# A change to a kernel

A Trainium2 kernel in raw Bass. Each change is traced through the code before it is run; then its result is given, and at the end why.

## The inputs

From the reference program:

~~~python
D_MODEL = 2048
BATCH = 1
SEQ = 256
DEPTH = 2
N_A_LAYERS = DEPTH // 2
N_B_LAYERS = DEPTH - N_A_LAYERS
HEAD_DIM = 128
ROT_DIM = HEAD_DIM // 4
ROPE_THETA = 500000.0
NORM_EPS = 1e-6
NEG_INF = -1e30
A_PATTERNS = ((128, 1), (512, 4), (2048, 16))
N_A_GROUPS = len(A_PATTERNS)
A_HEADS = 8
A_GROUP_WIDTH = A_HEADS * HEAD_DIM
A_QKV_WIDTH = N_A_GROUPS * 3 * A_GROUP_WIDTH
BAND_BLOCK = 128
B_HEADS = 8
B_QK_WIDTH = B_HEADS * 2 * HEAD_DIM
B_V_DIM = 2 * HEAD_DIM
B_V_WIDTH = B_HEADS * B_V_DIM
Q_BLOCK = 128
D_FF = 4 * D_MODEL
N_MOD = 6
kernel_name = "yoco_dilated_diffattn_adaln_trunk"
~~~

The reference program's inputs, by name, type and shape:

~~~text
x: float32 [1, 256, 2048]
c: float32 [1, 2048]
positions: int32 [1, 256]
ada_w: float32 [2, 2048, 12288]
ada_b: float32 [2, 12288]
norm_g: float32 [2, 2, 2048]
a_w_qkv: float32 [1, 2048, 9216]
a_q_gain: float32 [1, 3, 128]
a_k_gain: float32 [1, 3, 128]
a_w_o: float32 [1, 1024, 2048]
kv_ada_w: float32 [2048, 4096]
kv_ada_b: float32 [4096]
kv_norm_g: float32 [2048]
kv_w_k: float32 [2048, 2048]
kv_w_v: float32 [2048, 2048]
kv_k_gain: float32 [2, 128]
b_w_q: float32 [1, 2048, 2048]
b_q_gain: float32 [1, 2, 128]
b_lambda: float32 [1, 4, 128]
b_subln_g: float32 [1, 256]
b_w_o: float32 [1, 2048, 2048]
mlp_w1: float32 [2, 2048, 8192]
mlp_w2: float32 [2, 8192, 2048]
~~~

## The kernel

This version passes the check below. Parts that the changes do not touch are left out, as marked.

~~~python
import math
from contextlib import ExitStack
import numpy as np
import concourse.bass as bass
from concourse import mybir
P = 128
SEQ = 256
T = SEQ // P
D = 2048
KT = D // P
NC = 512
PK = 2
PIECES = KT // PK
SLOTS = 6
ADA_SLOTS = 2
HD = 128
# ... lines 17 to 26 left out
MAPS = 4
# ... lines 28 to 40 left out
    def up(self, k=1):
        self.n += k
        return self.n
# ... lines 44 to 47 left out
def cols(i, size):
    return slice(i * size, (i + 1) * size)
def after(*lists, first=0):
    return [(c, j) for c, js in enumerate(lists, first) for j in js]
FIRST_PIECES = 4
PE_TILES = (1, 1, 1, 1)
# ... lines 54 to 57 left out
DRAIN = 2
HOLD = 4
ADA_WO = after((0, 2), (0, 2), (0,), first=1)
ADA_ENTRY = after((5, 7))
# ... lines 62 to 70 stand in the diff
    with ctx:
        def sb(name, shape, dt=F32):
            return ctx.enter_context(nc.sbuf_tensor(name, shape, dt))
        sems = {}
# ... lines 75 to 83 left out
        acc = sb("acc", [P, D])
        gate = sb("gate", [P, 4, NC])
        xs = sb("xs", [P, T, D])
        work = sb("work", [P, 2 * D])
        hT_hi = sb("hT_hi", [P, KT, T * P], F32R)
# ... lines 89 to 101 left out
        modc = sb("modc", [P, 10, KT])
# ... lines 103 to 115 left out
        m8 = sb("m8", [P, 8])
        mn8 = sb("mn8", [P, 8])
        neg8 = sb("neg8", [P, 8])
        diff8 = sb("diff8", [P, 8])
        corr8 = sb("corr8", [P, 8])
        d8 = sb("d8", [P, 8])
        r8 = sb("r8", [P, 8])
# ... lines 123 to 127 left out
        lam = sb("lam", [P, 8])
# ... lines 129 to 135 left out
        marks = sb("marks", [P, PIECES])
# ... lines 137 to 142 left out
        qT = sb("qT", [P, 16, T * P])
        kT = sb("kT", [P, MAPS, T * P])
        vv = sb("vv", [P, T, NC])
        sm = sb("sm", [P, MAPS, 3 * P])
# ... lines 147 to 154 left out
        tr = [ctx.enter_context(nc.psum_tensor(f"tr{b}", [P, NC], F32)) for b in range(2)]
        sc = ctx.enter_context(nc.psum_tensor("sc", [P, NC], F32))
        ov = ctx.enter_context(nc.psum_tensor("ov", [P, NC], F32))
        sta = st_a[:, :].rearrange("p (t n) -> p t n", t=T)
        stb = st_b[:, :].rearrange("p (t n) -> p t n", t=T)
# ... lines 160 to 165 stand in the diff
        av = ada_in.rearrange("(n p) c -> n p c", p=P)
        raw_in = [sem(f"raw_in{s}") for s in range(SLOTS)]
        hi_done = sem("hi_done")
        lo_done = sem("lo_done")
# ... lines 170 to 172 left out
        ada_used = sem("ada_used")
# ... lines 174 to 176 left out
        tr_free = [sem(f"tr_free{b}") for b in range(2)]
        vec_full, col_full, row_full = sem("vec_full"), sem("col_full"), sem("row_full")
        hT_full, mid_full, qk_full, pt_full = sem("hT_full"), sem("mid_full"), sem("qk_full"), sem("pt_full")
        modulated = sem("modulated")
        hT_split = sem("hT_split")
        hi_part = sem("hi_part")
        sc_full, sc_free = sem("sc_full"), sem("sc_free")
# ... lines 184 to 189 left out
        smx_done, p_done, mix_done = sem("smx_done"), sem("p_done"), sem("mix_done")
        sub_rms, den_inv = sem("sub_rms"), sem("den_inv")
        mod_done, x_sq, x_sum = sem("mod_done"), sem("x_sq"), sem("x_sum")
# ... lines 193 to 219 left out
            def chunk(ch, pieces=PIECES, ada=()):
                for j in range(pieces):
                    weight_piece()
                    if (ch, j) in ada:
                        ada_piece()
# ... lines 225 to 287 left out
        def _(pe):
# ... lines 289 to 419 left out
                def step():
                    if quarter == 0:
                        n["ada"].up(KT)
                        pe.wait_ge(ada_used, n["ada"].n + ADA_SLOTS)
                    claim_tr(quarter % 2)
                    pe.matmul(tr[quarter % 2][:, :], ones[:, :], acc_rows[:, quarter, :], start=True,
                              stop=True).then_inc(row_full, 1)
# ... lines 427 to 435 left out
                def step():
                    if m == 0:
                        for b in range(2):
                            pe.wait_ge(tr_free[b], n[f"tr{b}"].n + 1)
                    pe.wait_ge(sc_free, n["sc"].up())
                    q, k = qT[:, q0 + m, :], kT[:, m, :]
                    pe.matmul(sc[:, 0:P], q[:, 0:P], k[:, 0:P], start=True, stop=True)
                    pe.matmul(sc[:, P:3 * P], q[:, P:2 * P], k[:, :], start=True, stop=True).then_inc(sc_full, 1)
                return step
            def p_transposes(i, m, ready, name):
                def step():
                    pe.wait_ge(ready, n[name].up())
                    claim_tr(i)
                    for c in range(3):
                        last = pe.transpose(tr[i][:, c * P:(c + 1) * P], sm[:, m, c * P:(c + 1) * P], ident[:, :])
                    last.then_inc(pt_full, 1)
# ... lines 452 to 462 left out
                def step():
                    pe.wait_ge(ov_free, n["ov"].up())
                    values_ready(par, back)
                    for i in range(2):
                        wait_pt(i)
                        last = pv(i, HD, 2 * HD * i, (2 * pair + i) * HD)
                    last.then_inc(ov_full, 1)
                return step
            def pv_head(h, back, later=0):
                def step():
                    pe.wait_ge(ov_free, n["ov"].up())
                    values_ready(1, back)
                    wait_pt(h, later)
                    pv(h, 2 * HD, 0, h * 2 * HD).then_inc(ov_full, 1)
# ... lines 477 to 485 left out
            def also(side, *others):
                side = {j: list(steps) for j, steps in side.items()}
                for other in others:
                    for j, steps in other.items():
                        side[j] = side.get(j, []) + list(steps)
                return side
# ... lines 492 to 588 left out
            side, ready = build(PIECES // 2, modulate=False, ahead=2, between=4)
# ... lines 590 to 595 left out
            def mlp(sums, gate_at):
                gemm_arrive(0)
                def block(number, last=False):
                    first = [n["tr0"].n, n["tr1"].n]
                    def hidden(par):
                        def step():
                            pe.wait_ge(read_out[par], n[f"ro{par}"].n + 1)
                            for kp in range(2):
                                claim_tr(kp)
                                pair_transposes(
                                    kp, lambda k, t: stb[:, t, (PK * kp + k) * P:(PK * kp + k + 1) * P]
                                ).then_inc(mid_full, 1)
                        return step
                    def mid_ready(j):
                        late = 2 if number == 0 and j >= 2 * (gate_at + 1) else 0
                        pe.wait_ge(tr_free[j % 2], first[j % 2] + j // 2 + 2 + late)
# ... lines 612 to 622 left out
                    else:
                        gemm(1, PIECES, mid_hi, mid_lo, side=sides[6])
                        gemm(0, *h)
                block(0)
                for number in (1, 2):
                    block(number)
                block(3, True)
            mlp(True, 1)
# ... lines 631 to 638 stand in the diff
                sums = {1: halves(sum_rows, 1), 3: halves(sum_columns, 1)}.get(u, {})
                gemm(0, *h, side=also(scores_, sums))
                last_unit = attn_b(3 * MAPS, 0)
                early = {5: last_unit[0][0], 6: last_unit[0][1], 7: last_unit[0][2]} if u == 3 else {}
                gemm(1, *h, side=also(values_, qk, early))
            pe.wait_ge(ov_free, n["ov"].n + 1)
            scores_, values_ = last_unit
            scores_[3][0]()
            side, ready = build(source=lambda kt, t: head_out[:, kt // 2, t, (kt % 2) * P:(kt % 2 + 1) * P],
                                modulate=False, between=1)
            def last_pair():
                pe.wait_ge(ov_free, n["ov"].n + 1)
# ... lines 651 to 658 left out
        def _(act):
            n = Counts()
            def split():
# ... lines 662 to 664 left out
                act.activation(w_hi[:, s, :], w_raw[:, s, :], ACT.Copy).then_inc(hi_done, 1)
            def chunk(pieces, side=None):
                for j in range(pieces + 1):
                    for step in (side or {}).get(j, ()):
                        step()
                    if j < pieces:
                        split()
            def ended(back):
                act.wait_ge(mm_done, n["w"].n + SLOTS - back)
            def chained(ins):
                ins.then_inc(seq_a, 1)
                act.wait_ge(seq_a, n["seq"].up())
            def qk_stats(par, back=4, places=None):
                def step():
# ... lines 679 to 686 left out
                    act.activation(rms[:, :], ssq[:, :], ACT.Sqrt, bias=eps_t[:, :], scale=1.0 / HD).then_inc(rms_done, 1)
                return step
            def qk_scale(par):
                def step():
                    act.wait_ge(rstd_done, n["rstd"].up())
                    act.wait_ge(qk_full, n["qk"].n)
# ... lines 693 to 701 left out
            def move_tile0(dst, first, kinds=1):
                def step():
                    n["qk"].up(2)
                    act.wait_ge(qk_full, n["qk"].n - 1)
                    source = tr[0][:, :].rearrange("p (m n) -> p m n", m=MAPS)
                    for c in range(kinds):
                        last = act.activation(dst[:, c::kinds, 0:P], source[:, c::kinds, :], ACT.Copy,
                                              scale=gain_cols[:, first + c:first + c + 1])
                    last.then_inc(tr_free[0], 1)
                return step
            def values(par, back=4):
                def step():
                    ended(back)
# ... lines 715 to 726 stand in the diff
                                       accum_out=d8[:, 2 * m + 1:2 * m + 2]).then_inc(p_done, 1)
                return step
            def move_pt():
                n["pt"].up(2)
                act.wait_ge(pt_full, n["pt"].n - 1)
                act.activation(pT[:, 0, :], tr[0][:, 0:3 * P], ACT.Copy).then_inc(tr_free[0], 1)
            def sub_stats():
                act.wait_ge(ov_full, n["ov"].up())
                act.activation(st_b[:, 0:2 * HD], ov[:, 0:2 * HD], ACT.Square, accum_out=ssv[:, 0:1])
                chained(act.activation(st_b[:, 2 * HD:4 * HD], ov[:, 2 * HD:4 * HD], ACT.Square, accum_out=ssv[:, 1:2]))
                act.activation(rmsv[:, :], ssv[:, :], ACT.Sqrt, bias=eps_t[:, :],
                               scale=1.0 / (2 * HD)).then_inc(sub_rms, 1)
# ... lines 739 to 746 left out
                def step():
                    act.wait_ge(x_done, n["x"].up())
                    squares(c)
                return step
            def root():
                act.wait_ge(x_sum, n["xs"].up())
                act.activation(rmsx[:, :], sumx[:, :], ACT.Sqrt, bias=eps_t[:, :], scale=1.0 / D).then_inc(x_rms, 1)
            def first_values():
                ended(7)
                act.activation(vv[:, 0, :], sc[:, :], ACT.Copy).then_inc(sc_free, 1)
                act.activation(vv[:, 1, :], ov[:, :], ACT.Copy).then_inc(ov_free, 1)
            def high(j, sections, first=False):
                bank = tr[0 if first else j % 2]
                def step():
# ... lines 761 to 763 left out
                    act.wait_ge(hT_full, n["hT"].n)
                    source = bank[:, :]
                    if sections:
                        if j == 0 or first:
                            act.wait_ge(mod_done, n["mod"].up())
                        if n["modulated"].n >= 2:
                            act.wait_ge(hT_split, n["modulated"].n - 1)
                        for k in range(PK):
                            g_col, s_col = (modc[:, x, PK * j + k:PK * j + k + 1] for x in sections)
                            part = slice(k * T * P, (k + 1) * T * P)
                            last = act.activation(stb[:, j % 2, part], bank[:, part], ACT.Identity, bias=s_col,
                                                  scale=g_col)
                        last.then_inc(modulated, 1)
                        act.wait_ge(modulated, n["modulated"].up())
                        source = stb[:, j % 2, :]
# ... lines 779 to 784 stand in the diff
                def step():
                    ready = (x_half, x_done)[t]
                    act.wait_ge(ready, n[("half", "x")[t]].up())
                    act.wait_ge(x_sq, n["sq"].n)
                    act.activation((sc, ov)[t][:, :], xs[:, t, cols(3, NC)], ACT.Square,
                                   accum_out=ssx[:, t, 3:4]).then_inc(x_sq_last, 1)
# ... lines 791 to 793 left out
                    act.activation(rmsx[:, t:t + 1], ssx[:, t, 3:4], ACT.Sqrt, bias=partx[:, t:t + 1],
                                   scale=1.0 / D).then_inc(x_rms, 1)
                return step
            def high_unit(u, sections):
                t, quad = divmod(u, 2)
                def step():
                    if u == 0:
                        act.wait_ge(mod_done, n["mod"].up())
                    act.wait_ge(hT_full, n["hT"].up())
                    act.wait_ge(hT_split, n["modulated"].n - 2 * u + 2 * max(u - 1, 0))
                    for j in (2 * quad, 2 * quad + 1):
                        for k in range(PK):
                            part = cols(PK * (j % 2) + k, P)
                            g_col, s_col = (modc[:, x, PK * j + k:PK * j + k + 1] for x in sections)
                            last = act.activation(stb[:, u % 2, part], tr[u % 2][:, part], ACT.Identity, bias=s_col,
                                                  scale=g_col)
                        last.then_inc(modulated, 1)
                        act.wait_ge(modulated, n["modulated"].up())
                        act.activation(hT_hi[:, PK * j:PK * (j + 1), cols(t, P)],
                                       stb[:, u % 2, cols(j % 2, PK * P)].rearrange("p (k n) -> p k n", k=PK),
                                       ACT.Copy).then_inc(hi_part, 1)
                return step
            def arrive(before, sections):
# ... lines 817 to 827 stand in the diff
            act.wait_ge(vec_done, 1)
            act.activation(c_act[:, :], vec[:, V_C, :], ACT.Exp, scale=-1.0).then_inc(c_exp, 1)
            act.wait_ge(x_in_done, 16)
            for c in range(4):
# ... lines 832 to 834 left out
            act.activation(lam[:, 2:4], lam[:, 0:2], ACT.Exp).then_inc(lam_exp, 1)
# ... lines 836 to 845 left out
            q4, k4 = qT[:, 0:MAPS, :], kT[:, :, :]
# ... lines 847 to 852 left out
            def group(g, last):
                if g:
                    chunk(PIECES, {4: [qk_stats(0), move_pt], 5: [qk_scale(0)], 6: [move_pt], 8: [move_tile0(q4, g)]})
                    chunk(PIECES, {4: [qk_stats(1)], 5: [qk_scale(1)], 8: [move_tile0(k4, GROUPS + g)]})
                    chunk(PIECES, {4: [values(0)]})
# ... lines 858 to 872 stand in the diff
            def mlp(final, sections):
                chunk(PIECES, arrive([squares_of(2)], sections))
                def block(last=False):
                    def relu(par):
                        def step():
                            ended(4)
                            for t in range(T):
                                last = act.activation(sta[:, t, :], main[par][t][:, :], ACT.Relu)
                            last.then_inc(relu_done, 1)
                        return step
                    def mid(c):
                        def step():
                            for kp in range(2):
                                act.wait_ge(mid_full, n["mid"].up())
                                kt = 4 * c + PK * kp
                                act.activation(mid_hi[:, kt:kt + PK, :],
                                               tr[kp][:, :].rearrange("p (k n) -> p k n", k=PK),
                                               ACT.Copy).then_inc(hi_part, 1)
# ... lines 891 to 901 left out
                    block()
                block(True)
            mlp(False, (S_SCALE_M0, S_SHIFT_M0))
            for ch in range(4):
# ... lines 906 to 923 stand in the diff
            mlp(True, (S_SCALE_M1, S_SHIFT_M1))
        @block.vector
        def _(dve):
            n = Counts()
            def chained(ins):
                ins.then_inc(seq_v, 1)
                dve.wait_ge(seq_v, n["seq"].up())
            def split():
# ... lines 932 to 936 left out
            def ada_piece(kt, total=acc):
# ... lines 938 to 944 left out
                else:
                    dve.wait_ge(ada_used, a - 1 + ADA_SLOTS)
                    ins = dve.scalar_tensor_tensor(out=total[:, :], in0=piece, scalar=c_act[:, kt:kt + 1],
                                                   in1=total[:, :], op0=ALU.mult, op1=ALU.add)
                ins.then_inc(ada_used, 1)
            def first_ada(j, a):
# ... lines 951 to 954 left out
                tiles = FIRST_PIECES - PE_TILES[a]
                for k in range(tiles):
# ... lines 957 to 959 left out
                    else:
                        if k == 0:
                            dve.wait_ge(ada_used, ADA_SLOTS + i)
                        ins = dve.scalar_tensor_tensor(out=total, in0=piece, scalar=c, in1=total,
# ... lines 964 to 986 left out
                def step():
                    dve.wait_ge(col_full, n["col"].up())
                    dve.tensor_reduce(sums[:, quarter * 4:(quarter + 1) * 4],
                                      tr[quarter % 2][:, :].rearrange("p (k n) -> p k n", k=4),
                                      mybir.AxisListType.X, ALU.add).then_inc(tr_free[quarter % 2], 1)
                return step
            def add_columns(at, signal=None):
                def step():
                    settled()
                    ins = dve.tensor_tensor(modc[:, at, :], modc[:, at, :], sums[:, :], ALU.add)
                    if signal:
                        ins.then_inc(signal, 1)
                return step
            def add_mixed_columns(i):
                def step():
                    settled()
                    dst = modc[:, S_SHIFT_T1:S_SHIFT_T1 + MIXED, cols(i, 4)]
                    dve.tensor_tensor(dst, dst, sums[:, :].rearrange("p (s k) -> p s k", s=MIXED), ALU.add)
# ... lines 1005 to 1007 left out
                def step():
                    if quarter == 0:
                        dve.wait_ge(gate_bias, n["gate"].up(16))
                    dve.wait_ge(row_full, n["row"].up())
                    dve.tensor_tensor(gate[:, quarter, :], tr[quarter % 2][:, :], gate[:, quarter, :],
                                      ALU.add).then_inc(tr_free[quarter % 2], 1)
# ... lines 1014 to 1017 left out
            def invert_rms():
                dve.wait_ge(rms_done, n["rms"].up())
                dve.reciprocal(rstd[:, :], rms[:, :]).then_inc(rstd_done, 1)
            def rope(first, kinds=1):
                def step():
# ... lines 1023 to 1032 left out
                    dve.tensor_tensor(rotary, rot[:, 0], rot[:, 1], ALU.add).then_inc(roped, 1)
                return step
            def move_tile1(dst, first, kinds=1):
                def step():
                    dve.wait_ge(qk_full, n["qk"].up(2))
                    source = tr[1][:, :].rearrange("p (m n) -> p m n", m=MAPS)
                    for c in range(kinds):
                        last = dve.tensor_scalar(dst[:, c::kinds, P:2 * P], source[:, c::kinds, :],
                                                 gain_cols[:, first + c:first + c + 1], None, ALU.mult)
                    last.then_inc(tr_free[1], 1)
                return step
            def mask_scores(m, mask):
                def step():
                    dve.wait_ge(sc_full, n["sc"].up())
                    dve.memset(scratch[:, :], 0.0)
                    for t, c in ((0, slice(0, P)), (1, slice(P, 3 * P))):
                        last = dve.tensor_tensor_reduce(sm[:, m, c], sc[:, c], mask[:, c], SCALE, NEG, ALU.add,
                                                        ALU.max, m8[:, 2 * m + t:2 * m + t + 1])
                    last.then_inc(sc_free, 1)
                return step
            def running_max(quad):
                def step():
                    dve.wait_ge(sc_free, n["sc"].n + 1)
                    chained(dve.tensor_tensor(mn8[:, :], m8[:, :], m_old[:, quad, :], ALU.max))
                    dve.tensor_scalar(neg8[:, :], mn8[:, :], -1.0, None, ALU.mult)
# ... lines 1058 to 1066 stand in the diff
            def merge(quad, pair):
                def step():
                    dve.wait_ge(ov_full, n["ov"].up())
                    if pair == 1:
                        chained(dve.tensor_tensor(den[:, quad, :], den[:, quad, :], corr8[:, :], ALU.mult))
                        dve.tensor_tensor(den[:, quad, :], den[:, quad, :], d8[:, :], ALU.add)
                    for i in range(2):
                        for t in range(T):
                            m = 2 * pair + i
                            o = group_out[:, quad * MAPS + m, t, :]
                            last = dve.scalar_tensor_tensor(
                                out=o, in0=o, scalar=corr8[:, 2 * m + t:2 * m + t + 1],
# ... lines 1079 to 1099 stand in the diff
                    chained(dve.reciprocal(rstdv[:, :], rmsv[:, :]))
                    chained(dve.tensor_scalar(rstdv[:, :], rstdv[:, :], 1.0 - LAM_INIT, None, ALU.mult))
                    for t in range(T):
                        last = dve.scalar_tensor_tensor(
                            out=head_out[:, head, t, :], in0=ov[:, t * 2 * HD:(t + 1) * 2 * HD],
                            scalar=rstdv[:, t:t + 1], in1=subg[:, :], op0=ALU.mult, op1=ALU.mult)
                    last.then_inc(ov_free, 1)
                return step
            def low(j, source, done):
# ... lines 1109 to 1130 stand in the diff
                    low(j, tr[j % 2][:, :], tr_free[j % 2])
                return step
            def sum_x():
                dve.wait_ge(x_sq, n["sq"].up(4))
                chained(dve.tensor_tensor(pairx[:, :, :], ssx[:, :, 0:2], ssx[:, :, 2:4], ALU.add))
                dve.tensor_tensor(sumx[:, :], pairx[:, :, 0], pairx[:, :, 1], ALU.add).then_inc(x_sum, 1)
            def sum_part():
# ... lines 1138 to 1140 left out
                dve.tensor_scalar(partx[:, :], sumx[:, :], 1.0 / D, EPS, ALU.mult, ALU.add).then_inc(x_sum, 1)
            def tile_recip(t):
                def step():
                    dve.wait_ge(x_rms, n["xr"].up())
                    dve.reciprocal(rstdx[:, t:t + 1], rmsx[:, t:t + 1]).then_inc(x_rstd, 1)
                    dve.wait_ge(x_rstd, n["xr"].n)
                return step
            def stage_unit(u):
                t, quad = divmod(u, 2)
                def step():
                    dve.wait_ge(hT_full, n["hT"].n + u - 1)
# ... lines 1152 to 1163 stand in the diff
                                          stb[:, u % 2, cols(j % 2, PK * P)].rearrange("p (k n) -> p k n", k=PK),
                                          part.bitcast(F32), ALU.subtract).then_inc(hT_split, 1)
                return step
            def leave(t, back=0):
                def step():
                    if t == 0:
                        dve.wait_ge(tile_done, n["tile"].up())
                    else:
                        ended(back)
                    settled()
                    scaled_y = dve.tensor_tensor(sta[:, t, :], main[1][t][:, :], gate[:, 3, :], ALU.mult)
                    chained(scaled_y)
                    if t == 1:
                        dve.sem_inc(read_out[1], 1)
# ... lines 1178 to 1184 stand in the diff
                    dve.scalar_tensor_tensor(out=scale, in0=scale, scalar=1.0, in1=vec[:, V_G + g, :],
# ... lines 1186 to 1196 stand in the diff
                dve.reciprocal(rstdx[:, :], rmsx[:, :]).then_inc(x_rstd, 1)
            def ended(back):
                dve.wait_ge(mm_done, n["w"].n + SLOTS - back)
            def update(c, back=4):
                def step():
                    ended(back)
# ... lines 1203 to 1226 left out
            dve.tensor_scalar(residue[:, :], residue_i[:, :], 0.0, NEG, ALU.is_gt, ALU.mult).then_inc(residue_done, 1)
            dve.wait_ge(vec_full, 1)
            dve.tensor_copy(vec[:, :, :].rearrange("p a b -> p (a b)"), tr[0][:, 0:96]).then_inc(tr_free[0], 1)
            dve.wait_ge(tr_free[0], 2)
# ... lines 1231 to 1234 left out
            dve.tensor_tensor(c_act[:, :], c_act[:, :], vec[:, V_C, :], ALU.mult).then_inc(c_ready, 1)
# ... lines 1236 to 1281 left out
                def step():
                    settled()
                    dve.reciprocal(rden[:, quad * 8:(quad + 1) * 8], den[:, quad, :]).then_inc(den_inv, 1)
# ... lines 1285 to 1313 left out
            lows = [low_of_heads(j) for j in range(PIECES)]
# ... lines 1315 to 1320 left out
            def mlp(sections, g, ada, first_ada, kt0, gate_at):
# ... lines 1322 to 1324 left out
                    def step():
                        dve.wait_ge(relu_done, n["relu"].up())
                        for t in range(T):
                            last = dve.scalar_tensor_tensor(out=stb[:, t, :], in0=main[par][t][:, :], scalar=0.0,
                                                            in1=sta[:, t, :], op0=ALU.max, op1=ALU.mult)
                        last.then_inc(read_out[par], 1)
                    return step
                def mid(c):
                    def step():
                        for kp in range(2):
                            dve.wait_ge(mid_full, n["mid"].up())
                            dve.wait_ge(hi_part, n["hi"].up())
                            kt = 4 * c + PK * kp
                            dve.tensor_tensor(mid_lo[:, kt:kt + PK, :],
                                              tr[kp][:, :].rearrange("p (k n) -> p k n", k=PK),
                                              mid_hi[:, kt:kt + PK, :].bitcast(F32),
                                              ALU.subtract).then_inc(tr_free[kp], 1)
                    return step
                def block(i, last=False):
                    sides = [{4: [square(1 - c % 2)], 7: [mid(c - 1)]} for c in range(1, 5)]
                    sides += [{4: [update(c)]} for c in range(3)]
                    first = i == 0
# ... lines 1347 to 1350 left out
                    for c in range(7):
                        chunk(c, PIECES, sides[c], first_ada if first else ada, kt0 if first else 0)
                    if not last:
                        chunk(7, PIECES, {4: [update(3)]})
                for i in range(4):
                    block(i, i == 3)
            mlp((S_SCALE_M0, S_SHIFT_M0), 1, ADA_MLP, ADA_GATE + ADA_FIRST, DRAIN + len(ADA_WO), 2)
# ... lines 1358 to 1378 stand in the diff
                if u == 3:
                    side[6] += all_sums[0:2]
# ... lines 1381 to 1390 stand in the diff
            section_chunk(11, {4: [update(2)], 5: all_sums[0:2], 6: [*all_sums[2:4], add_columns(S_SHIFT_M1)]})
            mlp((S_SCALE_M1, S_SHIFT_M1), 3, (), ADA_GATE_B, 0, 4)
            leave(0)()
            leave(1)()
        @block.gpsimd
        def _(pool):
            n = Counts()
            def chained(ins):
                ins.then_inc(seq_g, 1)
                pool.wait_ge(seq_g, n["seq"].up())
            def stage(pairs, source):
                for j in pairs:
                    if n["hT"].n > 1:
                        pool.wait_ge(hT_full, n["hT"].n - 1)
                    n["hT"].up()
                    for dst, src, scale in source(j, stx[:, j % 2, :]):
                        last = pool.tensor_scalar(dst, src, scale, 1.0, ALU.mult, ALU.mult)
                    last.then_inc(staged, 1)
            def x_rows(j, dst):
# ... lines 1410 to 1440 left out
            for quad in range(2):
                pool.wait_ge(den_inv, quad + 1)
                stage(range(2 * quad, 2 * quad + 2), head_rows)
            def arrive(updates):
                for t in range(T):
                    n["hT"].up(2)
                    pool.wait_ge(x_rstd, updates + t)
                    pool.wait_ge(hT_full, n["hT"].n - 2)
                    pool.tensor_scalar(stx[:, 1, :], xs[:, t, cols(1, NC)], rstdx[:, t:t + 1], 1.0, ALU.mult,
                                       ALU.mult).then_inc(staged, 1)
# ... lines 1451 to 1457 stand in the diff
    from concourse import bacc
    from concourse.bass_utils import run_bass_kernel_spmd
    f = {k: np.asarray(v) for k, v in inputs.items()}
# ... lines 1461 to 1467 left out
    first = [np.concatenate([w[:, cols(j, PK * P)] for w in ada[0:2]], axis=1) for j in range(PIECES)]
    ada[0:2] = [w.reshape(FIRST_PIECES, KT // FIRST_PIECES, P, NC).transpose(0, 2, 1, 3).reshape(-1, D) for w in first]
    bias = [b for _, b in order]
# ... lines 1471 to 1477 left out
        for quad in range(2):
# ... lines 1479 to 1508 left out
    for name, a in arrays.items():
        args.append(nc.dram_tensor(name, a.shape, mybir.dt.from_np(a.dtype), kind="ExternalInput").ap())
    args.append(nc.dram_tensor("out", (SEQ, D), F32, kind="ExternalOutput").ap())
# ... lines 1512 to 1514 left out
~~~

## The check

Each version is built for the chip and then run in the instruction-level simulator with its race detector on. The run must end, and the outputs must be finite and agree with the reference within bounds. A version can fail by a data race, a semaphore race, a deadlock, NaN or inf, wrong values, a read of memory that it has not written, or a refusal by the build. The simulator fills memory that was never written with NaN and refuses most reads of bytes that still belong to an earlier tile.

## Change 1, to the kernel above

~~~diff
--- before.py
+++ after.py
@@ -62,9 +62,9 @@
 ADA_GATE = after((1, 3, 5, 7), (0, 2, 4))
 ADA_FIRST = after((3, 5, 7), (1, 4, 7), (0, 2, 5), (0, 2, 5), (0, 1, 2, 4), first=2)
 ADA_MLP = after((1, 5), (1, 5), (1, 5), (1, 5), (1, 5), (0, 2, 5), (0, 2, 4))
-ADA_Q = after((), (0, 5, 7), (0, 5, 7), (0, 5, 7), (7,), (0, 5, 7), (0, 1, 2))
-ADA_K = after((7,), (0, 1, 5, 7), (0, 2, 5, 7), (0, 1, 5, 7), (0, 1, 2), first=2)
-ADA_V = after((7,), (0, 3, 5, 7), (0, 2, 7), (5, 6, 7), (0, 3, 5, 6, 7), first=6)
+ADA_Q = after((), (0, 5, 7), (0, 5, 7), (0, 5, 7), (0, 3, 6), (0, 5, 7), (0,))
+ADA_K = after((5, 6), (3, 5, 6, 7), (0, 2, 5, 6), (3, 5, 6, 7), (0, 1), first=2)
+ADA_V = after((7,), (3, 5, 6, 7), (0, 2, 7), (5, 6, 7), (0, 3, 5, 6, 7), first=6)
 ADA_GATE_B = after((0, 2, 5, 7), (0, 2, 5, 7), (0, 3, 6), (0, 2, 4))
 def trunk(nc, x_in, vecs_in, pos_in, gain_rot_in, gain_cols_in, subg_in, lamb_in, ada_in, bias_cols_in, bias_rows_in, w_in, out):
     ctx = ExitStack()
@@ -160,6 +160,7 @@
         stx = st_x[:, :].rearrange("p (t n) -> p t n", t=T)
         gate_flat = gate[:, :, :].rearrange("p n c -> p (n c)")
         acc_rows = acc[:, :].rearrange("p (n c) -> p n c", c=NC)
+        xnT = work[:, :].rearrange("p (k n) -> p k n", n=T * P)
         group_out = work[:, 0:D].rearrange("p (h t e) -> p h t e", t=T, e=HD)
         head_out = work[:, :].rearrange("p (h t e) -> p h t e", t=T, e=2 * HD)
         wv = w_in.rearrange("(n p) c -> n p c", p=P)
@@ -631,8 +632,9 @@
             gemm_arrive(0)
             for ch in range(1, 4):
                 gemm(ch % 2, *h, side=qk)
-            side, ready = build()
-            gemm(0, *h, side=also(side, {5: [qk_transposes]}), ready=ready)
+            kept_split = n["split"].n
+            n["split"].up(PIECES)
+            gemm(0, *h, side=qk, ready=lambda j: pe.wait_ge(hT_split, kept_split + j + 1))
             gemm(1, *h, side=qk)
             for u in range(1, 4):
                 scores_, values_ = attn_b((u - 1) * MAPS, 1)
@@ -715,12 +717,20 @@
                     act.activation(vv[:, 0, :], main[par][0][:, :], ACT.Copy)
                     act.activation(vv[:, 1, :], main[par][1][:, :], ACT.Copy).then_inc(read_out[par], 1)
                 return step
-            def exps(running):
+            def exps():
                 def step():
                     act.wait_ge(smx_done, n["smx"].up())
-                    if running:
-                        act.activation(corr8[:, :], diff8[:, :], ACT.Exp)
+                    act.activation(corr8[:, :], diff8[:, :], ACT.Exp)
                     for m in range(MAPS):
+                        act.activation(sm[:, m, 0:P], sm[:, m, 0:P], ACT.Exp, bias=neg8[:, 2 * m:2 * m + 1],
+                                       accum_out=d8[:, 2 * m:2 * m + 1])
+                        act.activation(sm[:, m, P:3 * P], sm[:, m, P:3 * P], ACT.Exp, bias=neg8[:, 2 * m + 1:2 * m + 2],
+                                       accum_out=d8[:, 2 * m + 1:2 * m + 2]).then_inc(p_done, 1)
+                return step
+            def exps_of(head):
+                def step():
+                    act.wait_ge(smx_done, n["smx"].up())
+                    for m in (2 * head, 2 * head + 1):
                         act.activation(sm[:, m, 0:P], sm[:, m, 0:P], ACT.Exp, bias=neg8[:, 2 * m:2 * m + 1],
                                        accum_out=d8[:, 2 * m:2 * m + 1])
                         act.activation(sm[:, m, P:3 * P], sm[:, m, P:3 * P], ACT.Exp, bias=neg8[:, 2 * m + 1:2 * m + 2],
@@ -779,6 +789,22 @@
                     act.activation(hT_hi[:, PK * j:PK * (j + 1), :].rearrange("p k n -> p (k n)"), source,
                                    ACT.Copy).then_inc(hi_part, 1)
                 return step
+            def kept_high(j, sections):
+                def step():
+                    if j == 0:
+                        act.wait_ge(mod_done, n["mod"].up())
+                    ended(PIECES)
+                    act.wait_ge(hT_split, n["modulated"].n - 1)
+                    for k in range(PK):
+                        kt = PK * j + k
+                        g_col, s_col = (modc[:, x, kt:kt + 1] for x in sections)
+                        last = act.activation(stb[:, j % 2, cols(k, T * P)], xnT[:, kt, :], ACT.Identity, bias=s_col,
+                                              scale=g_col)
+                    last.then_inc(modulated, 1)
+                    act.wait_ge(modulated, n["modulated"].up())
+                    act.activation(hT_hi[:, PK * j:PK * (j + 1), :].rearrange("p k n -> p (k n)"), stb[:, j % 2, :],
+                                   ACT.Copy).then_inc(hi_part, 1)
+                return step
             def load_sqrt():
                 act.activation(scratch_a[:, :], eps_t[:, :], ACT.Sqrt)
             def tile_root(t):
@@ -817,11 +843,6 @@
                 units = [high_unit(u, sections) for u in range(2 * T)]
                 side = {2: [load_sqrt, *before, tile_root(0), units[0]], 3: [units[1], tile_root(1)], 4: units[2:4]}
                 for j in range(HOLD, PIECES):
-                    side[j + 1] = [high(j, sections)]
-                return side
-            def entry(before, sections=None, pairs=PIECES):
-                side = {4: list(before) + [high(j, sections) for j in range(4)]}
-                for j in range(4, pairs):
                     side[j + 1] = [high(j, sections)]
                 return side
             act.wait_ge(eps_set, 1)
@@ -858,15 +879,15 @@
                 else:
                     chunk(PIECES, {3: [qk_stats(1, 5), qk_scale(1)], 5: [move_tile0(q4, g), qk_stats(0, 6)],
                                    6: [qk_scale(0)], 7: [first_values], 8: [move_tile0(k4, GROUPS + g)]})
-                chunk(PIECES, {4: [qk_stats(1)], 5: [qk_scale(1)], 8: [move_tile0(q4, g), exps(True)]})
+                chunk(PIECES, {4: [qk_stats(1)], 5: [qk_scale(1)], 8: [move_tile0(q4, g), exps()]})
                 chunk(PIECES, {4: [qk_stats(0), move_pt], 5: [qk_scale(0)], 6: [move_pt],
                                8: [move_tile0(k4, GROUPS + g)]})
                 if not last:
-                    chunk(PIECES, {4: [values(1)], 8: [exps(True)]})
+                    chunk(PIECES, {4: [values(1)], 8: [exps()]})
             for g in range(GROUPS):
                 group(g, g == GROUPS - 1)
             heads = [high(j, None) for j in range(PIECES)]
-            chunk(PIECES // 2, {4: [*heads[0:2], values(1), exps(True), move_pt, move_pt, *heads[2:4]]})
+            chunk(PIECES // 2, {4: [*heads[0:2], values(1), exps(), move_pt, move_pt, *heads[2:4]]})
             chunk(PIECES // 2)
             for c in range(2):
                 chunk(PIECES // 2, {4: [squares_of(c)]})
@@ -906,18 +927,18 @@
                 chunk(PIECES, {4: [qk_stats(1 - ch % 2)], 5: [qk_scale(1 - ch % 2)],
                                8: [move_tile0(qT[:, (ch - 1) * MAPS:ch * MAPS, :], 8, 2)]} if ch
                       else arrive([], (S_SCALE_T1, S_SHIFT_T1)))
-            side = entry([], (S_SCALE_KV, S_SHIFT_KV))
-            side[6].append(qk_stats(1, 6, (sc, ov)))
-            side[7].append(qk_scale(1))
+            side = {j + 1: [kept_high(j, (S_SCALE_KV, S_SHIFT_KV))] for j in range(PIECES)}
+            side[4].append(qk_stats(1, places=(sc, ov)))
+            side[5].append(qk_scale(1))
+            side[8].append(move_tile0(qT[:, 3 * MAPS:4 * MAPS, :], 8, 2))
             chunk(PIECES, side)
             n["ov"].up(4 * GROUPS)
-            chunk(PIECES, {2: [move_tile0(qT[:, 3 * MAPS:4 * MAPS, :], 8, 2)], 4: [qk_stats(0)], 5: [qk_scale(0)],
-                           8: [move_tile0(k4, 6, 2)]})
+            chunk(PIECES, {4: [qk_stats(0)], 5: [qk_scale(0)], 8: [move_tile0(k4, 6, 2)]})
             for u in range(1, 4):
-                chunk(PIECES, {4: [values(1)], 8: [exps(False)]})
+                chunk(PIECES, {4: [values(1)], 7: [exps_of(0)], 8: [exps_of(1)]})
                 chunk(PIECES, {4: [qk_stats(0), move_pt], 5: [qk_scale(0)], 6: [sub_stats],
                                8: [move_tile0(k4, 6, 2), sub_stats]})
-            chunk(PIECES, {4: [*heads[0:4], values(1), exps(False)], 5: [heads[4]], 6: [heads[5]], 8: [move_pt]})
+            chunk(PIECES, {4: [*heads[0:4], values(1), exps_of(0), exps_of(1)], 5: [heads[4]], 6: [heads[5]], 8: [move_pt]})
             chunk(PIECES, {1: [sub_stats], 2: [heads[6], sub_stats], 3: [heads[7]]})
             for c in range(2):
                 chunk(PIECES, {4: [squares_of(c)]})
@@ -1058,9 +1079,12 @@
                     chained(dve.tensor_tensor(diff8[:, :], m_old[:, quad, :], mn8[:, :], ALU.subtract))
                     dve.tensor_copy(m_old[:, quad, :], mn8[:, :]).then_inc(smx_done, 1)
                 return step
-            def negate_max():
-                dve.wait_ge(sc_free, n["sc"].n + 1)
-                dve.tensor_scalar(neg8[:, :], m8[:, :], -1.0, None, ALU.mult).then_inc(smx_done, 1)
+            def negate_max(head):
+                def step():
+                    dve.wait_ge(sc_free, n["sc"].n + 1)
+                    dve.tensor_scalar(neg8[:, cols(head, 4)], m8[:, cols(head, 4)], -1.0, None,
+                                      ALU.mult).then_inc(smx_done, 1)
+                return step
             def move_pt():
                 dve.wait_ge(pt_full, n["pt"].up(2))
                 dve.tensor_copy(pT[:, 1, :], tr[1][:, 0:3 * P]).then_inc(tr_free[1], 1)
@@ -1079,21 +1103,22 @@
                                 in1=ov[:, (i * T + t) * HD:(i * T + t + 1) * HD], op0=ALU.mult, op1=ALU.add)
                     last.then_inc(ov_free, 1)
                 return step
-            def mix():
-                dve.wait_ge(p_done, n["p"].up(MAPS))
-                chained(dve.reciprocal(r8[:, :], d8[:, :]))
-                r = r8[:, :].rearrange("p (h c t) -> p h c t", c=2, t=T)
-                chained(dve.tensor_scalar(r[:, :, 1, :], r[:, :, 1, :], lam[:, 5:6], None, ALU.mult))
-                tiles = [(h, t, slice(0, P) if t == 0 else slice(P, 3 * P)) for h in range(2) for t in range(T)]
-                for h, t, c in tiles:
-                    last = dve.tensor_scalar(sm[:, 2 * h, c], sm[:, 2 * h, c], r[:, h, 0, t:t + 1], None, ALU.mult)
-                chained(last)
-                for h, t, c in tiles:
-                    last = dve.scalar_tensor_tensor(out=sm[:, 2 * h, c], in0=sm[:, 2 * h + 1, c],
-                                                    scalar=r[:, h, 1, t:t + 1], in1=sm[:, 2 * h, c],
-                                                    op0=ALU.mult, op1=ALU.add)
-                    if t == 1:
-                        last.then_inc(mix_done, 1)
+            def mix(h):
+                def step():
+                    dve.wait_ge(p_done, n["p"].up(2))
+                    chained(dve.reciprocal(r8[:, cols(h, 4)], d8[:, cols(h, 4)]))
+                    r = r8[:, cols(h, 4)].rearrange("p (c t) -> p c t", t=T)
+                    tiles = [(t, slice(0, P) if t == 0 else slice(P, 3 * P)) for t in range(T)]
+                    dve.tensor_scalar(r[:, 1, :], r[:, 1, :], lam[:, 5:6], None, ALU.mult)
+                    for t, c in tiles:
+                        last = dve.tensor_scalar(sm[:, 2 * h, c], sm[:, 2 * h, c], r[:, 0, t:t + 1], None, ALU.mult)
+                    chained(last)
+                    for t, c in tiles:
+                        last = dve.scalar_tensor_tensor(out=sm[:, 2 * h, c], in0=sm[:, 2 * h + 1, c],
+                                                        scalar=r[:, 1, t:t + 1], in1=sm[:, 2 * h, c],
+                                                        op0=ALU.mult, op1=ALU.add)
+                    last.then_inc(mix_done, 1)
+                return step
             def sub_norm(head):
                 def step():
                     dve.wait_ge(sub_rms, n["sub"].up())
@@ -1109,22 +1134,34 @@
                 dve.tensor_tensor(hT_lo[:, PK * j:PK * (j + 1), :].rearrange("p k n -> p (k n)"), source,
                                   hT_hi[:, PK * j:PK * (j + 1), :].rearrange("p k n -> p (k n)").bitcast(F32),
                                   ALU.subtract).then_inc(done, 1)
-            def pair(j, first=False):
+            def pair(j, first=False, keep=False):
                 def step():
                     dve.wait_ge(hi_part, n["hi"].up())
-                    dve.memset(marks[:, j:j + 1], 0.0).then_inc(tr_free[0 if first else j % 2], 1)
+                    if not keep:
+                        dve.memset(marks[:, j:j + 1], 0.0).then_inc(tr_free[0 if first else j % 2], 1)
                     low(j, stb[:, j % 2, :], hT_split)
-                return step
-            def entry(before, sections, g):
-                def start():
+                    if keep:
+                        dve.tensor_copy(xnT[:, PK * j:PK * (j + 1), :].rearrange("p k n -> p (k n)"),
+                                        tr[j % 2][:, :]).then_inc(tr_free[j % 2], 1)
+                return step
+            def keep_unit(u):
+                t, quad = divmod(u, 2)
+                def step():
+                    dve.tensor_copy(xnT[:, cols(quad, 2 * PK), cols(t, P)],
+                                    tr[u % 2][:, :].rearrange("p (k n) -> p k n", n=P)).then_inc(tr_free[u % 2], 1)
+                return step
+            def kept_modulation(sections, g):
+                def step():
                     settled()
                     scale = modc[:, sections[0], :]
                     dve.scalar_tensor_tensor(out=scale, in0=scale, scalar=1.0, in1=vec[:, V_G + g, :],
                                              op0=ALU.add, op1=ALU.mult).then_inc(mod_done, 1)
-                side = {4: list(before) + [start] + [pair(j) for j in range(4)]}
-                for j in range(4, PIECES):
-                    side[j + 1] = [pair(j)]
-                return side
+                return step
+            def kept_low(j):
+                def step():
+                    dve.wait_ge(hi_part, n["hi"].up())
+                    low(j, stb[:, j % 2, :], hT_split)
+                return step
             def low_of_heads(j):
                 def step():
                     dve.wait_ge(hi_part, n["hi"].up())
@@ -1152,12 +1189,12 @@
                     dve.tensor_scalar(stx[:, u % 2, :], xs[:, t, cols(quad, NC)], rstdx[:, t:t + 1], None,
                                       ALU.mult).then_inc(staged_v, 1)
                 return step
-            def low_unit(u):
+            def low_unit(u, keep):
                 t, quad = divmod(u, 2)
                 def step():
                     for j in (2 * quad, 2 * quad + 1):
                         dve.wait_ge(hi_part, n["hi"].up())
-                        if j % 2:
+                        if j % 2 and not keep:
                             dve.memset(marks[:, u:u + 1], 0.0).then_inc(tr_free[u % 2], 1)
                         part = hT_hi[:, PK * j:PK * (j + 1), cols(t, P)]
                         dve.tensor_tensor(hT_lo[:, PK * j:PK * (j + 1), cols(t, P)],
@@ -1178,7 +1215,7 @@
                     xc = xs[:, t, cols(3, NC)]
                     dve.tensor_tensor(xc, xc, sta[:, t, :], ALU.add).then_inc((x_half, x_done)[t], 1)
                 return step
-            def arrive(sections, g):
+            def arrive(sections, g, keep=False):
                 def modulation():
                     settled()
                     scale = modc[:, sections[0], :]
@@ -1186,11 +1223,13 @@
                                              op0=ALU.add, op1=ALU.mult).then_inc(mod_done, 1)
                 def counted():
                     n["hT"].up(PIECES)
-                units = [low_unit(u) for u in range(2 * T)]
-                side = {2: [modulation, sum_part, leave(0), tile_recip(0), stage_unit(0), units[0], leave(1, 2)],
-                        3: [units[1], tile_recip(1), stage_unit(2), counted], 4: units[2:4]}
+                units = [low_unit(u, keep) for u in range(2 * T)]
+                kept = [[keep_unit(u)] if keep else [] for u in range(2 * T)]
+                side = {2: [modulation, sum_part, leave(0), tile_recip(0), stage_unit(0), units[0], leave(1, 2), *kept[0]],
+                        3: [units[1], tile_recip(1), stage_unit(2), *kept[1], counted],
+                        4: [units[2], *kept[2], units[3], *kept[3]]}
                 for j in range(HOLD, PIECES):
-                    side[j + 1] = [pair(j)]
+                    side[j + 1] = [pair(j, keep=keep)]
                 return side
             def x_recip():
                 dve.wait_ge(x_rms, n["xr"].up())
@@ -1358,21 +1397,23 @@
             for ch in range(4):
                 chunk(ch, PIECES, {4: [invert_rms], 5: [rope(8, 2)],
                                    8: [move_tile1(qT[:, (ch - 1) * MAPS:ch * MAPS, :], 8, 2)]} if ch else
-                      arrive((S_SCALE_T1, S_SHIFT_T1), 2), ADA_Q)
+                      arrive((S_SCALE_T1, S_SHIFT_T1), 2, True), ADA_Q)
             causal = [mask_scores(m, masks[:, 3, :]) for m in range(MAPS)]
             kv_ada = [(c - 4, j) for c, j in ADA_Q] + ADA_K + ADA_V
             def section_chunk(ch, side):
                 chunk(ch, PIECES, side, kv_ada)
-            side = entry([], (S_SCALE_KV, S_SHIFT_KV), 4)
-            n["hT"].up(2 * PIECES)
-            side[7].append(invert_rms)
-            side[8].insert(0, rope(8, 2))
+            side = {j + 1: [kept_low(j)] for j in range(PIECES)}
+            side[0] = [kept_modulation((S_SCALE_KV, S_SHIFT_KV), 4)]
+            n["hT"].up(PIECES)
+            side[4].append(invert_rms)
+            side[5].append(rope(8, 2))
+            side[8].append(move_tile1(qT[:, 3 * MAPS:4 * MAPS, :], 8, 2))
             section_chunk(0, side)
             n["p"].up(2 * MAPS * GROUPS)
-            section_chunk(1, {2: [move_tile1(qT[:, 3 * MAPS:4 * MAPS, :], 8, 2)], 4: [invert_rms], 5: [rope(6, 2)],
-                              8: [move_tile1(k4, 6, 2)]})
+            section_chunk(1, {4: [invert_rms], 5: [rope(6, 2)], 8: [move_tile1(k4, 6, 2)]})
             for u in range(1, 4):
-                side = {4: [causal[0]], 5: [causal[1]], 6: [causal[2]], 7: [causal[3]], 8: [negate_max]}
+                side = {4: [causal[0]], 5: [causal[1], negate_max(0)], 6: [causal[2]], 7: [causal[3], negate_max(1)],
+                        8: [mix(0)]}
                 if u == 1:
                     side[6] += all_rows[0:2]
                     side[7] += all_rows[2:4]
@@ -1381,10 +1422,11 @@
                     side[7] += all_sums[2:4]
                     side[8] += [add_columns(S_SCALE_M1)]
                 section_chunk(2 * u, side)
-                section_chunk(2 * u + 1, {2: [mix], 4: [move_pt, invert_rms], 5: [rope(6, 2)],
+                section_chunk(2 * u + 1, {1: [mix(1)], 4: [move_pt, invert_rms], 5: [rope(6, 2)],
                                           6: [sub_norm(2 * u - 2)], 8: [move_tile1(k4, 6, 2), sub_norm(2 * u - 1)]})
             section_chunk(8, {1: [causal[0]], 2: [causal[1]], 3: [causal[2]],
-                              4: [causal[3], negate_max, *lows[0:4]], 5: [lows[4]], 6: [lows[5], mix], 8: [move_pt]})
+                              4: [causal[3], negate_max(0), negate_max(1), *lows[0:4]], 5: [lows[4]],
+                              6: [lows[5], mix(0), mix(1)], 8: [move_pt]})
             section_chunk(9, {1: [sub_norm(6)], 2: [lows[6], sub_norm(7)], 3: [lows[7]],
                               4: [update(0)]})
             section_chunk(10, {4: [update(1)]})
@@ -1451,7 +1493,6 @@
                 stage(range(HOLD, PIECES), x_rows)
             arrive(2)
             arrive(4)
-            stage(range(PIECES), x_rows)
             n["hT"].up(PIECES)
             arrive(6)
 def kernel(**inputs):
~~~

### Trace

1. The diff in order.
- ADA_Q, ADA_K and ADA_V: slots at which modulation pieces are loaded and added into `acc`.
- `xnT`: new view of `work`, [P, 16, 256].
- PE: `build()` for the KV entry is replaced by `hT_split` waits.
- ACT: `exps()` loses its flag; `exps_of(head)` is new.
- ACT: `kept_high` reads `xnT`, writes `stb` and `hT_hi`; `entry` is removed.
- ACT schedules for the KV chunk and attention B.
- DVE: `negate_max(head)` and `mix(h)` work on four columns of `neg8`, `d8`, `r8`.
- DVE: `pair(keep)`, `keep_unit`, `kept_low`, `kept_modulation`, `low_unit(u, keep)`, `arrive(keep)`.
- DVE section schedules.
- Pool: one `stage(range(PIECES), x_rows)` is removed.

2. ADA counts. Old Q is 0+3+3+3+1+3+3 = 16, new Q is 0+3+3+3+3+3+1 = 16. Old K is 1+4+4+4+3 = 16, new K is 2+4+4+4+2 = 16. V is 1+4+3+3+5 = 16 both times. The totals that `n["ada"].up(KT)` expects are kept.

3. ADA positions. In `kv_ada`, Q is shifted by four chunks, so its last piece is now (2, 0). K starts with `first=2`: old (2, 7), new (2, 5) and (2, 6). `def ada_piece(kt, total=acc)` adds into one `acc`; K's first piece must therefore start a fresh sum there. Question: has Q's sum been consumed by then?

4. Q's sum is read by PE: `pe.matmul(tr[quarter % 2][:, :], ones[:, :], acc_rows[:, quarter, :]...)`, after `pe.wait_ge(ada_used, n["ada"].n + ADA_SLOTS)`. That is only a lower bound, so it does not hold back later pieces. DVE collects the rows in section 2 at unchanged places: `side[6] += all_rows[0:2]` and `side[7] += all_rows[2:4]`. Each waits for `row_full` and increments `tr_free`.

5. Section 2 by hand, as the listed positions give it. Old: slot 0..2 finish Q; slot 6 collects quarters 0, 1; slot 7 collects 2, 3; then piece (2, 7) starts K. The fourth `row_full` wait puts K's write after PE's last read of `acc`. New: slot 0 finishes Q; slot 5 runs K's first piece over all 2048 columns of `acc`; slot 6 then collects quarters 0, 1, and another K piece follows.

6. Quarter 2 uses `tr[0]` again, through `claim_tr(quarter % 2)`. Bank 0 holds quarter 0 until DVE's slot 6 step increments `tr_free[0]`, which stands behind K's slot 5 write on the DVE queue. Quarters 2 and 3 therefore read `acc` holding K's product. Quarters 0 and 1 have PE reads that no printed wait orders against the slot 5 write.

7. Could an unseen line close it? The start branch of `ada_piece` and the body of DVE's `chunk` are left out. The printed continuation branch waits only on `ada_used`, DVE's own chain. A wait for the four rows at slot 5 could not be met, as quarter 2 needs slot 6. V keeps (6, 7) behind `all_sums` at slots 6 and 7, which fits pieces being used at their listed slots. The finding stands unless the hidden chunk shifts them.

8. `xnT`: does anything overwrite it before `kept_high`? It spans all 4096 columns of `work`, and `head_out` shares them. The first `sub_norm` is in section 3, after section 0. DVE's copies precede `kept_modulation` on its queue, whose `mod_done` ACT awaits at j = 0. RAW is closed by `act.wait_ge(mod_done, ...)`.

9. `kept_high` overwrites `hT_hi` pair j at slot j+1. With w = base+j+1, `ended(PIECES)` asks for the previous chunk's pieces 0..j: j = 0 gives one, j = 3 four, j = 7 all eight. DVE's `hT_lo` write follows through `hi_part`. PE's `ready` asks for j+1 new `hT_split` increments, and `kept_low` gives one each. For `stb`, `act.wait_ge(hT_split, n["modulated"].n - 1)` protects the buffer used two pairs earlier.

10. `keep_unit` and `pair(keep=True)` read `tr[...]` after DVE has waited for `hi_part`, so ACT has left the bank. The skill's rule that two engines must not share a PSUM bank and quadrant at once is respected here. The bank is released exactly once: the memset is dropped where the copy carries the increment. A VectorE fp32 copy from PSUM to SBUF is legal.

11. `negate_max(0)` follows `causal[1]`, and its `sc_free` wait at n+1 covers that step's `m8` write. It writes `neg8[0:4]`, while head 1 owns 4:8. `exps_of(h)` gives two `p_done` increments and `mix(h)` takes `up(2)`; `smx_done` likewise pairs one with one.

12. `mix(h)`: `r8` index 4h+2c+t matches `d8` index 2m+t for m = 2h+c. The reciprocal is chained. The `lam` multiply is unchained, but `chained(last)` sits after it, and the ScalarE/VectorE queues are strict FIFO by the Trainium skill, so waiting for the last instruction covers the earlier ones before `r[:, 1, t]` is read.

13. Slots: ACT's slot 7 `exps_of(0)` needs DVE slot 5; DVE slot 8 `mix(0)` needs ACT slot 7; `exps_of(1)` needs DVE slot 7; `mix(1)` follows in the next chunk. Every edge points backwards, so no cycle arises.

14. Weighing. The kept-tile path and split heads close. The retimed K pieces do not: DVE begins to overwrite `acc` at (2, 5) while PE still has row sums to take, with nothing ordering quarters 0 and 1, and quarters 2 and 3 getting wrong sums for `gate`. The race detector would meet the unordered pair before values are compared. Forecast: a data race on `acc`, with wrong values as the alternative.

Verdict before the run: it fails with a data race (chance of passing: 27 in 100).

### Result

The version failed with a data race.

~~~text
RaceCondition: Single-core race (core 0)
WRITE(acc) without proper synchronization with prior op READ(acc) which is PE instruction #6430, but this WRITE is only synchronized with PE instructions through #6429.
Prior Instruction I-9572 :  PE Matmult wait:S[tr_free0]>=81 out=[dt.float32@tr0_set:[[512, 128], [1, 512]]] in=[dt.float32@acc_set:[[2048, 128], [1, 512]], dt.float32@ones_set:[[128, 128], [1, 128]]] start_tensor_calc=True stop_tensor_calc=True tile_size=(128, 128) tile_position=(0, 0)  update:S[row_full]++1
Current Instruction I-20169 : DVE TensorScalarPtr wait:S[ada_in0]>=1168 out=[dt.float32@acc_set:[[2048, 128], [1, 2048]]] in=[dt.float32@ada_raw_set:[[4096, 128], [1, 2048]], dt.float32@c_act_set:[[16, 128], [1, 1]]] op0=AluOpType.mult reverse0=False op1=AluOpType.bypass reverse1=False apply_transpose=False is_tensor_scalar_addr=False is_scalar_tensor_tensor=False is_tensor_tensor_scan=False negate_second_output=False  update:S[ada_used]++1
~~~

## Trying a fix

Steps 5 and 6 found it. PE #6430 (I-9572) is a row-sum matmul reading `acc` into `tr0`; DVE I-20169, a plain multiply into all 2048 columns, is K's first piece at (2, 5), ordered only through #6429. It must follow the fourth `row_full` wait at slot 7.

~~~diff
--- before.py
+++ after.py
@@ -64,5 +64,5 @@
 ADA_MLP = after((1, 5), (1, 5), (1, 5), (1, 5), (1, 5), (0, 2, 5), (0, 2, 4))
 ADA_Q = after((), (0, 5, 7), (0, 5, 7), (0, 5, 7), (0, 3, 6), (0, 5, 7), (0,))
-ADA_K = after((5, 6), (3, 5, 6, 7), (0, 2, 5, 6), (3, 5, 6, 7), (0, 1), first=2)
+ADA_K = after((7,), (3, 5, 6, 7), (0, 2, 5, 6), (3, 5, 6, 7), (0, 1, 2), first=2)
 ADA_V = after((7,), (3, 5, 6, 7), (0, 2, 7), (5, 6, 7), (0, 3, 5, 6, 7), first=6)
 ADA_GATE_B = after((0, 2, 5, 7), (0, 2, 5, 7), (0, 3, 6), (0, 2, 4))
~~~

K again starts at (2, 7), the place that passed before the change, behind all four `row_full` waits. The count stays 1+4+4+4+3 = 16. The piece moved to (6, 2) still precedes the column sums at slots 6 and 7 and V's start at (6, 7). Q, V and the other retimed K slots stay. The remaining risk is a second fault in the kept tile or the split heads, whose traced orders close but touch left-out lines. Chance of passing: 80 in 100.

The patched version passed the check.

The pass confirms the cause and cures the fault: the overwrite now has a real order after the row reads. It gives up K's two early places in section 2, while the middle chunks keep the new ones. That a slot's steps run before its piece rests on the left-out `chunk`, which the try did not say. The patched version was not run on a chip.

## Why change 1 failed

`acc` holds one running modulation sum at a time, so a piece that starts a new sum may run only after the PE has read the old one. The rule comes from the code. Before the change, `(7,)` placed K's first piece behind the row collections of its slot.

A chip would be harmed (not run): quarters 2 and 3 are read only after DVE releases their banks, when `acc` already holds K's product.

The trace in hindsight. Steps 5 and 6 decided it. Recounted: 16 pieces for Q, K and V, old and new; Q's last piece at (2, 0) and K's first at (2, 5).

Steps 5 to 7 rested on the left-out `chunk` and start branch of `ada_piece`, and step 9 on left-out counters. The message settles that no hidden wait orders the overwrite after the PE read. The patched version keeps `xnT`, the split heads and the changed waits, and passes. That settles the doubts of steps 8 to 13 for the checker only. The wrong sums that steps 6 and 14 give for quarters 2 and 3 follow from the code, but no run compared them.

To carry over. When work is rescheduled in a kernel that reuses one accumulator, check that the first overwriting piece of each new sum is ordered after the last read of the old one, here through the last wait that collects it. Equal piece counts do not show that this order survives.
